# A change to a kernel

A Trainium2 kernel in raw Bass. Each change is traced through the code before it is run; then its result is given, and at the end why.

## The inputs

From the reference program:

~~~python
D_MODEL = 1024
BATCH = 1
SEQ = 256
DEPTH = 2
N_A_LAYERS = (DEPTH + 1) // 2
N_B_LAYERS = DEPTH // 2
DIFF_HEAD_DIM = 64
DIFF_V_DIM = 2 * DIFF_HEAD_DIM
DIFF_HEADS = D_MODEL // DIFF_V_DIM
MOBA_HEAD_DIM = 64
MOBA_HEADS = D_MODEL // MOBA_HEAD_DIM
MOBA_BLOCK = 256
MOBA_TOPK = 3
D_FF = 4 * D_MODEL
REL_BUCKETS = 32
REL_MAX_DIST = 128
REL_HEADS = 2 * DIFF_HEADS
Q_BLOCK = 128
DEEPNORM_ALPHA = (2 * DEPTH) ** 0.25
DEEPNORM_BETA = (8 * DEPTH) ** -0.25
LN_EPS = 1e-5
N_MIXERS = 2
N_HEADS = 16
HEAD_DIM = 64
ATTN_WIDTH = N_HEADS * HEAD_DIM
NSA_KV_GROUPS = 4
NSA_Q_PER_GROUP = N_HEADS // NSA_KV_GROUPS
CMP_BLOCK = 32
CMP_STRIDE = 16
CMP_HIDDEN = 2 * HEAD_DIM
SLC_BLOCK = 64
SLC_TOPK = 16
WINDOW = 512
FORCE_SCORE = 1.0e4
NSA_IN_COLS = ATTN_WIDTH + 6 * NSA_KV_GROUPS * HEAD_DIM + 3 * N_HEADS
FOX_IN_COLS = 3 * ATTN_WIDTH + N_HEADS
FOX_F_BIAS_INIT = 3.0
ROPE_THETA = 10000.0
PEER_HEADS = 8
PEER_N_KEYS = 128
PEER_N_EXPERTS = PEER_N_KEYS * PEER_N_KEYS
def setup_inputs(seed=0):
    out = dict(first_inputs(seed))
    for name, value in second_inputs(seed + 1).items():
        if name != "x":
            out[name + "_2"] = value
    return out
def setup_inputs(seed=0):
    import zlib
    import numpy as np
    out = dict(_drawn_inputs(seed))
    spreads = {}
    factors = {'lam_a': 8.0,
     'subln_a': 8.0,
     'l0_attn_norm_2': 6.565,
     'l0_cmp_pe_k_2': 8.0,
     'l0_cmp_pe_v_2': 8.0,
     'l0_ffn_norm_2': 8.0,
     'l0_peer_wq_2': 3.946,
     'l0_peer_keys_2': 3.954,
     'l0_peer_u_2': 4.386,
     'l0_peer_v_2': 3.958,
     'l1_attn_norm_2': 6.081,
     'l1_f_bias_2': 4.15,
     'l1_ffn_norm_2': 8.0,
     'l1_peer_wq_2': 4.276,
     'l1_peer_keys_2': 4.287,
     'l1_peer_u_2': 4.701,
     'l1_peer_v_2': 4.228,
     'final_norm_2': 2.791}
    for name, (base, spread) in spreads.items():
        noise = np.random.default_rng([zlib.crc32(name.encode()), seed]).standard_normal(out[name].shape)
        drawn = base * np.exp(spread * noise) if base else spread * noise
        out[name] = __import__('jax').numpy.asarray(drawn.astype(out[name].dtype))
    for name, factor in factors.items():
        out[name] = (out[name] * factor).astype(out[name].dtype)
    return out
~~~

## The kernel

This version passes the check below. Parts that the changes do not touch are left out, as marked.

~~~python
from contextlib import ExitStack
import math
import numpy as np
import concourse.bass as bass
from concourse import mybir
F32 = mybir.dt.float32
F32R = mybir.dt.float32r
U32 = mybir.dt.uint32
ALU = mybir.AluOpType
ACT = mybir.ActivationFunctionType
AX = mybir.AxisListType
P = 128
SEQ = 256
TILES = SEQ // P
D = 1024
KT = D // P
# ... lines 17 to 19 left out
HD = 64
HEADS = 16
# ... lines 22 to 26 left out
NEG = -1.0e30
# ... lines 28 to 39 left out
MLP_CH = D_FF // NC
ROUTED_AT = P_HEADS + 2
PCOLS = 3 * D
LINE = 384
SEQUENCE = (["in0"] * 6 + ["out0"] * 2 + ["mlp0"] * 16 + ["in1"] * 6 + ["out1"] * 2 + ["mlp1"] * 16
            + ["nsa"] * 5 + ["cmp"] * 4 + ["nsa_out"] * 2 + ["wq0"] * 4
            + ["fox"] * 6 + ["fox_out"] * 2 + ["wq1"] * 4)
N_PANELS = len(SEQUENCE)
FIRST = {name: SEQUENCE.index(name) for name in SEQUENCE}
SPLIT = {name: FIRST[name] - (SEQUENCE.count("cmp") if FIRST[name] > FIRST["cmp"] else 0) for name in SEQUENCE}
CHUNKS = 4
# ... lines 51 to 68 left out
def shape_constants():
    c = np.zeros((P, C_COLS), np.float32)
    def put(name, a):
        at, w = C_AT[name]
# ... lines 73 to 76 left out
    first = np.where(q[None, :] <= q[:, None], 0.0, NEG)
# ... lines 78 to 93 left out
    rel = SEQ - 1 - np.arange(LINE)
# ... lines 95 to 106 left out
WIDTH = {"in0": 6, "out0": 2, "in1": 6, "out1": 2, "nsa": 5, "nsa_out": 2, "wq0": 4, "fox": 6, "fox_out": 2,
         "wq1": 4}
def schedule():
# ... lines 110 to 117 left out
    for layer in range(2):
        s += [("turn", "h"), ("dense", f"in{layer}")]
        if layer == 0:
            s += [("lambda", None)]
        s += [("attend", layer)]
        if layer == 0:
            s += [("head_sums", None), ("roots", 16), ("head_apply", None)]
        s += [("turn", "o"), ("dense", f"out{layer}")] + layer_norm("proj")
        s += [("turn", "h"), ("mlp", layer)] + layer_norm("mlp")
    s += rms_norm(None) + [("turn", "xn"), ("dense", "nsa"), ("rotate", None), ("compress", None), ("widen", None),
                           ("place", None), ("placed", None), ("attend", 2), ("attend", 3), ("cmp_max", None),
                           ("cmp_exp", None), ("cmp_norm", None), ("cmp_turn", None), ("cmp_turned", None),
                           ("cmp_out", None), ("cmp_add", None), ("turn", "o"), ("dense", "nsa_out")]
    s += experts(0)
    s += rms_norm(None) + [("turn", "xn"), ("dense", "fox"), ("forget_in", None), ("forget_log", None),
                           ("forget_out", None), ("attend", 4), ("turn", "o"), ("dense", "fox_out")]
# ... lines 134 to 144 stand in the diff
          probe=None):
    lines_dram = nc.dram_tensor("bias_lines", (HEADS, P, LINE), F32).ap()
    with ExitStack() as ctx:
        def sb(name, shape, dt=F32):
            return ctx.enter_context(nc.sbuf_tensor(name, shape, dt))
        def sem(name):
            return ctx.enter_context(nc.semaphore(name))
        h = sb("h", [P, TILES, D])
        gain = sb("gain", [P, 2, 2 * D])
        xn = sb("xn", [P, TILES, D])
        o = sb("o", [P, TILES, D])
# ... lines 156 to 160 left out
        stat = sb("stat", [P, 64])
# ... lines 162 to 180 left out
        xT = sb("xT", [P, KT, SEQ], F32R)
        hT = sb("hT", [P, 2, 4, SEQ], F32R)
        sb("between", [P, TILES * PCOLS - 2 * 4 * SEQ + HI_AT])
        ring_hi = sb("ring_hi", [P, 2, PANEL], F32R)
        xT_lo = sb("xT_lo", [P, KT, SEQ], F32R)
        ps = ctx.enter_context(nc.psum_tensor("ps", [P, 8, NC], F32))
# ... lines 187 to 192 left out
        ident = const("ident")
# ... lines 194 to 217 left out
        S = [z(2, S_COLS) for _ in range(2)]
# ... lines 219 to 260 left out
        urow = [z(D) for _ in range(RING)]
        vrow = [z(D) for _ in range(RING)]
        diag = [z(P) for _ in range(RING)]
# ... lines 264 to 272 left out
        keys_landed = sem("keys_landed")
        out_landed = sem("out_landed")
# ... lines 275 to 280 stand in the diff
        proj_ready = sem("proj_ready")
        proj_read = sem("proj_read")
# ... lines 283 to 338 left out
        def _(sp):
# ... lines 340 to 342 left out
            pairs = N_PANELS // 2
            with sp.Fori(1, pairs) as i:
# ... lines 345 to 347 left out
            for n in range(2 * pairs, N_PANELS):
# ... lines 349 to 351 left out
        def _(pe):
            phase = Phases(pe)
            mm, tr = nc.tensor.matmul, nc.tensor.transpose
            def panel(first, i2, u):
# ... lines 356 to 368 stand in the diff
                mm(out, a, d, start=False, stop=False)
# ... lines 370 to 398 stand in the diff
                        for n, a in enumerate(tokens(k, t)):
                            mm(ps[:, 4 + t, 0:cols], a.bitcast(F32), w[:, k * cols:(k + 1) * cols],
                               start=k == 0 and n == 0, stop=k == KT - 1 and n == 1)
            def attend(call):
                base = PAIRS * call
                vcol, kind = VALUES[call], KIND[call]
                def turn_qk(i, u):
# ... lines 406 to 408 left out
                    for j in range(2):
                        for t in range(TILES):
                            at = j * SEQ + t * P
                            last = tr(ps[:, u, at:at + P], stage[u][:, t, j, :], ident)
# ... lines 413 to 465 left out
                with pe.Fori(0, PAIRS // 2 - 1) as i:
# ... lines 467 to 469 left out
                        values(i, u)
                        scores(i + 1, u)
# ... lines 472 to 485 stand in the diff
                            last = three(ps[:, 4 + t, :], tokens(k, t),
                                         [a[:, k * NC:(k + 1) * NC] for a in parts], k == 0, k == KT - 1)
                        if t == 0:
                            last.then_inc(up_done, 1)
                    last.then_inc(panel_used, 1)
                def turn_hidden(j):
                    pe.wait_ge(hid_ready, j + (base + 1))
                    for k in range(4):
                        for t in range(TILES):
                            at = (k % 2) * SEQ + t * P
                            last = tr(ps[:, 6 + k // 2, at:at + P], hb[:, t, k * P:(k + 1) * P], ident)
                    last.then_inc(hidt_done, 1)
                def down(j, rel, i=0, start=False, stop=False):
                    slot = (first + rel) % 2
                    parts = ring_hi[:, slot, :], ring_lo[:, slot, :]
                    pe.wait_ge(hidt_ready, j + (base + 1))
                    for k in range(4):
                        split_step(rel, i, k)
                        for t in range(TILES):
                            for n in range(2):
                                at = k * D + n * NC
                                last = three(ps[:, 2 * t + n, :],
# ... lines 508 to 514 stand in the diff
                with pe.Fori(1, MLP_CH - 1) as j:
                    turn_hidden(j)
                    up(1, j)
                    down(j, 2, j)
                turn_hidden(MLP_CH - 1)
                down(MLP_CH - 1, 2 * MLP_CH - 1, stop=True)
            def compress():
                first = FIRST["cmp"]
                with pe.Fori(0, 2) as i:
                    def turn_one(g):
# ... lines 525 to 528 left out
                        for t in range(TILES):
                            last = tr(ps[:, u, t * P:(t + 1) * P], cstage[u][:, t, :], ident)
# ... lines 531 to 575 left out
            def expert_out(tile):
# ... lines 577 to 580 left out
                with pe.Fori(0, SLOTS // RING) as j:
                    for s in range(RING):
                        pe.wait_ge(v_landed[s], j * 16 + 16 * (tile * (SLOTS // RING) + 1))
                        pe.wait_ge(diag_ready, j * RING + (tile * SLOTS + s + 1))
                        for c in range(2):
                            last = mm(ps[:, banks[c], :], diag[s], vrow[s][:, c * NC:(c + 1) * NC],
                                      start=False, stop=False)
# ... lines 588 to 601 stand in the diff
                    if arg == "fox":
                        narrow(sw("wf"), HEADS)
# ... lines 604 to 610 stand in the diff
                    place()
                elif step == "cmp_turn":
                    for t in range(TILES):
                        for c in range(2):
                            at = (t * 2 + c) * P
                            tr(ps[:, 0, at:at + P], cmp_s[:, t, 8 * c:8 * c + 8, :], ident)
# ... lines 617 to 620 left out
                elif step == "keys":
                    key_scores(arg)
                elif step == "experts":
                    for t in range(TILES):
                        expert_out(TILES * arg + t)
# ... lines 626 to 632 stand in the diff
            copy, f = nc.scalar.copy, nc.scalar.activation
            def load_gain(norm):
                row, rows = GAIN_ROWS[norm]
                src = bass.AP(gains.tensor, row * D, [[0, P], [1, rows * D]])
                act.dma_start(gain[:, norm % 2, 0:rows * D], src).then_inc(gain_landed, 16)
            def upper(first, rel, i4=0, steps=range(CHUNKS)):
                slot = (first + rel) % 2
                act.wait_ge(landed[slot], i4 * 8 + 16 * ((first + rel) // 2 + 1))
                for c in steps:
# ... lines 642 to 652 stand in the diff
                        if t == 0:
                            apart(act, (proj_ready, i * 2 + (done + u + 1)))
                        else:
                            if more:
                                upper(first, u + 1, i * 2)
# ... lines 658 to 664 stand in the diff
                        for u in range(2):
                            one(i, u)
                else:
                    for n in range(2 * pairs):
                        one(n // 2, n % 2)
                for n in range(2 * pairs, count):
                    one(n // 2, n % 2, more=n + 1 < count)
            def attend(call):
                base = PAIRS * call
                def evict_qk(i, u):
# ... lines 675 to 677 left out
                    copy(qkT[u], ps[:, u, :].rearrange("p (a b) -> p a b", a=2)).then_inc(qk_ready, 1)
# ... lines 679 to 688 left out
                def evict_pt(i, u):
# ... lines 690 to 692 left out
                    copy(PT[u], ps[:, 4:6, 0:S_COLS]).then_inc(pt_ready, 1)
# ... lines 694 to 705 left out
            def mlp(layer):
                base, first = MLP_CH * layer, FIRST[f"mlp{layer}"]
                def relu(t, j, rel):
                    if t == 0:
                        act.wait_ge(up_done, j + (base + 1))
                    else:
                        act.wait_ge(panel_used, rel + (first + 1))
                    f(hb[:, t, :], ps[:, 4 + t, :], ACT.Relu)
                def square():
                    act.drain()
                    f(hb, hb, ACT.Square).then_inc(hid_ready, 1)
                def evict_hidden(j):
# ... lines 718 to 724 stand in the diff
                square()
                with act.Fori(0, MLP_CH - 1) as j:
                    evict_hidden(j)
                    relu(0, j + 1, j * 2 + 1)
                    upper(first, 2, j * 2)
                    relu(1, j + 1, j * 2 + 1)
                    square()
                    upper(first, 3, j * 2)
                evict_hidden(MLP_CH - 1)
            def key_scores(call):
                base = P_HEADS * call
                with act.Fori(0, P_HEADS // 2) as i:
                    for u in range(2):
# ... lines 738 to 740 left out
                        copy(qT[u], ps[:, u, :].rearrange("p (a b c) -> p a b c", a=2, b=TILES)).then_inc(k_tready, 1)
                        act.wait_ge(k_read, n + (AHEAD - 1))
                        act.wait_ge(k_sdone, n + (AHEAD + 1))
                        copy(over(ks_second[:, bass.ds(i * (4 * N_KEYS) + 2 * u * N_KEYS, 2 * N_KEYS)],
                                  [[N_KEYS, 2], [1, N_KEYS]]),
# ... lines 746 to 752 stand in the diff
                    act.dma_start(xn[:, 0, 0:2 * LINE], line_consts).then_inc(first_loaded, 16)
                    act.dma_start(lam_row[:, :], bass.AP(lam.tensor, 0, [[0, P], [1, 4 * HD]])).then_inc(first_loaded, 16)
                    act.wait_ge(first_loaded, 16 * 5)
                elif step == "turn":
                    evict_turned(turns)
                    turns += 1
                elif step == "dense":
                    if arg in ("wq0", "wq1"):
                        act.dma_start(keysT.rearrange("p a b -> p (a b)"), keys[int(arg[2])]).then_inc(keys_landed, 16)
                    if arg == "in0":
                        load_gain(0)
                        f(stat[:, 60:62], stat[:, 60:62], ACT.Exp)
                    evict_proj(FIRST[arg], WIDTH[arg], done)
                    done += WIDTH[arg]
                    if arg in ("wq0", "wq1"):
                        act.wait_ge(keys_landed, 16 * (int(arg[2]) + 1))
# ... lines 769 to 772 left out
                elif step == "roots":
                    f(stat[:, 0:arg], stat[:, 16:16 + arg], ACT.Sqrt)
                    if arg == TILES:
                        norms += 1
                        act.wait_ge(gain_landed, 16 * norms)
# ... lines 778 to 797 left out
                elif step == "experts":
                    groups = SLOTS // RING
                    def gelus(tile, first, last):
                        with act.Fori(first, last) as j:
# ... lines 802 to 806 left out
                    first, second = TILES * arg, TILES * arg + 1
                    gate_exps(first)
                    gelus(first, 0, ROUTED_AT)
                    gate_exps(second)
                    gelus(first, ROUTED_AT, groups)
                    gelus(second, 0, groups)
# ... lines 813 to 819 stand in the diff
            v = nc.vector
            def inverse_roots(n):
                r, x, y = (stat[:, k:k + n] for k in (0, 16, 32))
                v.reciprocal(y, r)
                dve.drain()
                v.tensor_tensor(r, y, y, ALU.mult)
                dve.drain()
                v.tensor_tensor(r, r, x, ALU.mult)
                dve.drain()
                v.tensor_scalar(r, r, -0.5, 1.5, ALU.mult, ALU.add)
                dve.drain()
                v.tensor_tensor(r, r, y, ALU.mult)
                dve.drain()
            def residual_norm_sums(source):
                for t in range(TILES):
                    for n in range(2):
                        a = h[:, t, n * NC:(n + 1) * NC]
                        b = pj[:, t, n * NC:(n + 1) * NC] if source == "proj" else ps[:, 2 * t + n, :]
                        v.scalar_tensor_tensor(out=a, in0=a, scalar=ALPHA, in1=b, op0=ALU.mult, op1=ALU.add)
# ... lines 839 to 842 left out
                dve.drain()
                for t in range(TILES):
# ... lines 845 to 860 stand in the diff
                    dve.drain()
                for t in range(TILES):
                    v.tensor_tensor_reduce(out=o[:, t, :], in0=h[:, t, :], in1=h[:, t, :], scale=1.0, scalar=0.0,
# ... lines 864 to 874 stand in the diff
                    p = i * 2 + (base + u)
                    apart(dve, (pt_done, p + (AHEAD - 1)), (s_done, p + (AHEAD + 1)))
# ... lines 877 to 884 left out
                    v.scalar_tensor_tensor(out=S[u], in0=ps[:, 2:4, 0:S_COLS], scalar=SCALE, in1=b,
                                           op0=ALU.mult, op1=ALU.add).then_inc(s_read, 1)
# ... lines 887 to 890 left out
                def finish(i, u):
# ... lines 892 to 905 left out
                    if kind == "diff":
# ... lines 907 to 910 left out
                        v.tensor_tensor(o[:, :, bass.ds(at, P)], over(otmp[u], [[P, TILES], [1, P]]),
                                        over(otmp[u][:, 2 * P:4 * P], [[P, TILES], [1, P]]), ALU.add).then_inc(o_read, 1)
                        return
                    src = over(ps[:, 6 + u, :], [[P, TILES], [HD, 2], [1, HD]])
                    w = over(fac[u][:, :], [[2, TILES], [1, 2], [0, HD]])
                    dst = over(o[:, 0, bass.ds(at, P)], [[D, TILES], [HD, 2], [1, HD]])
                    if kind == "window":
# ... lines 918 to 920 left out
                        v.tensor_tensor(dst, dst, prod, ALU.add).then_inc(o_read, 1)
                    else:
                        v.tensor_tensor(dst, src, w, ALU.mult).then_inc(o_read, 1)
# ... lines 924 to 931 left out
            def lower(name, rel, i2=0, steps=range(CHUNKS)):
                slot = (FIRST[name] + rel) % 2
                for c in steps:
                    dve.wait_ge(hi_ready, i2 * CHUNKS + (CHUNKS * (SPLIT[name] + rel) + c + 1))
                    at = slice(c * CH, (c + 1) * CH)
                    v.tensor_tensor(ring_lo[:, slot, at], ring[:, slot, at], ring_hi[:, slot, at].bitcast(F32),
                                    ALU.subtract).then_inc(lo_ready, 1)
            def mlp(layer):
                base, name = MLP_CH * layer, f"mlp{layer}"
                def lower_hidden(j):
# ... lines 942 to 948 stand in the diff
                    lower(name, 2, j * 2)
# ... lines 950 to 956 stand in the diff
                        for u in range(2):
                            lower(name, u, i * 2)
                elif WIDTH[name] >= 4:
                    for u in range(2):
# ... lines 961 to 973 stand in the diff
                cos, sin, sin2 = (const(c)[:, bass.ds(tile * HD + k, HD - k)]
                                  for c, k in (("rcos", 0), ("rsin", 0), ("rsin", half)))
                done = 0
                adds = []
                for at, dims in columns:
# ... lines 979 to 981 left out
                    def put(k, lo, w):
                        return over(buf[k][:, done + lo:done + lo + w], flat + [[1, w]])
                    def cols(lo, w):
                        return over(pj[:, at_tile, at + lo:at + lo + w], dims + [[1, w]])
                    v.tensor_tensor(put(0, 0, HD), cols(0, HD), over(cos, same + [[1, HD]]), ALU.mult)
                    v.tensor_tensor(put(1, 0, half), cols(half, half), over(sin, same + [[1, half]]), ALU.mult)
                    v.tensor_tensor(put(1, half, half), cols(0, half), over(sin2, same + [[1, half]]), ALU.mult)
# ... lines 989 to 993 left out
            def compress():
# ... lines 995 to 997 left out
                with dve.Fori(0, 2) as i:
                    for g in range(GROUPS):
# ... lines 1000 to 1007 left out
                        v.tensor_tensor(blk[u][:, :, 0:N_CMP], over(T2[u], [[2, CMP_KT], [CMP_STRIDE, N_CMP]]),
                                        over(pe_at, [[1, CMP_KT], [0, N_CMP]]), ALU.add).then_inc(c_blk, 1)
# ... lines 1010 to 1067 left out
            def choose_second_half(t):
                pick_keys(1)
                v.scalar_tensor_tensor(out=experts[:, t, :], in0=pick[:, 0], scalar=float(N_KEYS), in1=pick[:, 1],
                                       op0=ALU.mult, op1=ALU.add).then_inc(routed, 1)
                v.tensor_copy(pos_f[:, 0, 0:P_HEADS], over(best, [[TOPK, P_HEADS]]))
                dve.drain()
                v.tensor_tensor(best, best, over(pos_f[:, 0], [[1, P_HEADS], [0, TOPK]]), ALU.subtract)                    .then_inc(logits_ready, 1)
# ... lines 1075 to 1083 left out
            def group_in(tile, j):
                t, groups = tile % TILES, SLOTS // RING
                for s in range(RING):
                    dve.wait_ge(u_landed[s], j * 16 + 16 * (tile * groups + 1))
                    v.tensor_tensor_reduce(out=urow[s], in0=urow[s], in1=xn[:, t, :], scale=1.0, scalar=0.0,
                                           op0=ALU.mult, op1=ALU.add, accum_out=hdot[:, s:s + 1]).then_inc(u_used, 1)
# ... lines 1090 to 1093 left out
                for s in range(RING):
                    v.tensor_scalar(diag[s], ident, wslot[:, s:s + 1], None, ALU.mult).then_inc(diag_ready, 1)
                dve.drain()
            def expert_layer(layer):
                first, second = TILES * layer, TILES * layer + 1
# ... lines 1099 to 1101 left out
                gate_norm(first)
                with dve.Fori(0, P_HEADS) as j:
                    v.tensor_copy(ks1, over(ks_second[:, bass.ds(j * (2 * N_KEYS), 2 * N_KEYS)],
                                            [[N_KEYS, 2], [1, N_KEYS]]))
                    group_in(first, j)
# ... lines 1107 to 1109 left out
                group_in(first, P_HEADS)
                choose_second_half(1)
                group_in(first, P_HEADS + 1)
                gate_norm(second)
                with dve.Fori(ROUTED_AT, groups) as j:
                    group_in(first, j)
# ... lines 1116 to 1122 stand in the diff
                        v.memset(stat[:, 0:1], 0.0).then_inc(s, AHEAD)
                        dve.drain()
                    for s, n in ((proj_read, 2 * AHEAD), (u_used, RING), (v_used, 2 * RING)):
                        v.memset(stat[:, 0:1], 0.0).then_inc(s, n)
                        dve.drain()
                elif step == "lines":
                    for k in range(2):
                        a = lam_row[:, 2 * k * HD:(2 * k + 1) * HD]
                        v.tensor_tensor_reduce(out=a, in0=a, in1=lam_row[:, (2 * k + 1) * HD:(2 * k + 2) * HD],
                                               scale=1.0, scalar=0.0, op0=ALU.mult, op1=ALU.add,
                                               accum_out=stat[:, 60 + k:61 + k])
                    dve.wait_ge(line_done, 1)
                    v.tensor_tensor(lines, ps[0:HEADS, 0, 0:LINE], linemask, ALU.add).then_inc(lines_ready, 1)
                elif step == "lambda":
                    v.tensor_tensor(stat[:, 62:63], stat[:, 61:62], stat[:, 60:61], ALU.subtract)
                    dve.drain()
                    v.tensor_scalar(stat[:, 62:63], stat[:, 62:63], -LAM_INIT, None, ALU.add)
                elif step == "attend":
                    attend(arg)
                elif step == "head_sums":
                    sq = pj[:, :, 0:D]
                    v.tensor_tensor(sq, o[:, :, :], o[:, :, :], ALU.mult)
                    dve.drain()
                    v.tensor_reduce(over(stat[:, 0:16], [[8, TILES], [1, 8]]),
                                    over(pj[:, 0, :], [[PCOLS, TILES], [2 * HD, 8], [1, 2 * HD]]), AX.X, ALU.add)
                    dve.drain()
                    v.tensor_scalar(stat[:, 16:32], stat[:, 0:16], 1.0 / (2 * HD), LN_EPS, ALU.mult, ALU.add)
                elif step == "head_apply":
                    inverse_roots(16)
                    v.tensor_scalar(stat[:, 0:16], stat[:, 0:16], 1.0 - LAM_INIT, None, ALU.mult)
                    dve.drain()
                    heads = over(o[:, 0, :], [[2 * HD, 16], [1, 2 * HD]])
                    v.tensor_tensor(heads, heads, over(stat[:, 0:16], [[1, 16], [0, 2 * HD]]), ALU.mult)
# ... lines 1156 to 1175 stand in the diff
                    for t in range(TILES):
                        rotate(t, [r[:, t * GROUPS * HD:] for r in rot], (D, [[HD, GROUPS]]))
                elif step == "compress":
                    compress()
                elif step == "widen":
# ... lines 1181 to 1183 left out
                elif step == "placed":
                    v.tensor_copy(kcT, ps[:, 0, 0:GROUPS * CW].rearrange("p (a b) -> p a b", a=GROUPS))
                    for g in range(GROUPS):
                        c, k = g // 2, (g % 2) * PER_GROUP
                        v.tensor_tensor(bd[:, c, k:k + PER_GROUP, :],
                                        over(ps[:, 1, g * HD:(g + 1) * HD], [[0, PER_GROUP], [1, HD]]),
                                        over(const("bdmask")[:, k:k + PER_GROUP], [[1, PER_GROUP], [0, HD]]), ALU.mult)
# ... lines 1191 to 1219 left out
                elif step == "forget_in":
                    v.tensor_tensor(zf[:, 0], ps[:, 4:6, 0:HEADS], over(fb_row[:, :], [[0, TILES], [1, HEADS]]), ALU.add)
                    dve.drain()
                    v.tensor_scalar(zf[:, 1], zf[:, 0], -1.0, None, ALU.mult)
                    dve.drain()
                    v.tensor_tensor(zf[:, 1], zf[:, 0], zf[:, 1], ALU.max)
                elif step == "forget_out":
                    v.tensor_scalar(zf[:, 0], zf[:, 0], 0.0, None, ALU.min)
                    dve.drain()
                    v.tensor_tensor(zf[:, 0], zf[:, 1], zf[:, 0], ALU.subtract)
                    dve.drain()
                    v.tensor_scalar(logf8[:, :, :], zf[:, 0], 1.0 / SCALE, None, ALU.mult)
                elif step == "keys":
                    rank_first(arg)
                elif step == "experts":
                    expert_layer(arg)
# ... lines 1236 to 1242 stand in the diff
            g = nc.gpsimd
            def stage_pairs(call):
                base, kind = PAIRS * call, KIND[call]
                with pool.Fori(0, PAIRS // 2) as i:
                    for u in range(2):
# ... lines 1248 to 1255 left out
                        if kind in ("selected", "window"):
                            at = i * HD + (D + (2 if kind == "selected" else 4) * GROUPS * HD)
# ... lines 1258 to 1262 left out
            def gather(tile):
# ... lines 1264 to 1266 left out
                with pool.Fori(0, groups // 2) as i:
                    for b in range(2):
# ... lines 1269 to 1273 left out
                        for table, rows, used, there, first in ((tu, urow, u_used, u_landed, 1),
                                                                (tv, vrow, v_used, v_landed, RING + 1)):
                            for s in range(RING):
                                apart(pool, (used, n * RING + (s + first)))
# ... lines 1278 to 1284 stand in the diff
                    for slot in range(2):
                        pool.wait_ge(landed[slot], 16)
                    pool.wait_ge(lines_ready, 1)
                    pool.dma_start(lines_dram, over(lines, [[0, P], [1, LINE]])).then_inc(lines_out, 16)
                    pool.wait_ge(lines_out, 16)
                    later = bass.AP(lines_dram.tensor, P - 1, [[LINE - 1, P], [P * LINE, HEADS], [1, SEQ]])
                    early = bass.AP(lines_dram.tensor, 2 * P - 1, [[LINE - 1, P], [P * LINE, HEADS], [1, P]])
                    pool.dma_start(bias[:, :, P:S_COLS], later).then_inc(lines_in, 16)
                    pool.dma_start(bias[:, :, 0:P], early).then_inc(lines_in, 16)
                    pool.dma_start(smallw[:, :], small).then_inc(loaded, 16)
                    for dst, src, n in ((subln_row, subln, 2 * HD), (fb_row, fbias, HEADS)):
                        pool.dma_start(dst[:, :], bass.AP(src.tensor, 0, [[0, P], [1, n]])).then_inc(loaded, 16)
# ... lines 1297 to 1300 left out
                elif step == "compress":
                    with pool.Fori(0, 2) as i:
                        for k in range(GROUPS):
# ... lines 1304 to 1306 left out
                            g.tensor_copy(over(cstage[u], [[P, TILES], [HD, 2], [1, HD]]),
                                          over(pj[:, 0, bass.ds(i * (GROUPS * HD) + (D + k * HD), HD)],
                                               [[PCOLS, TILES], [0, 2], [1, HD]])).then_inc(c_staged, 1)
                elif step == "keys":
                    base = P_HEADS * arg
                    with pool.Fori(0, P_HEADS // 2) as i:
                        for u in range(2):
                            n = i * 2 + (base + u)
                            apart(pool, (k_tdone, n + (AHEAD - 1)))
                            g.tensor_copy(qs[u], pj[:, :, bass.ds(i * (4 * P) + u * 2 * P, 2 * P)]).then_inc(k_staged, 1)
# ... lines 1317 to 1323 stand in the diff
    a = {k: np.ascontiguousarray(np.asarray(v)) for k, v in inputs.items()}
    def panels_of(w, step=NC):
        r, c = w.shape
        return w.reshape(r // P, P, c // step, step).transpose(2, 1, 0, 3).reshape(c // step, P, -1)
    def down_of(w):
        return w.reshape(MLP_CH, 4, P, D).transpose(0, 2, 1, 3).reshape(MLP_CH, P, -1)
# ... lines 1330 to 1333 left out
    for layer in range(2):
        if layer == 0:
# ... lines 1336 to 1338 left out
        up, down = panels_of(a["w_up"][layer]), down_of(a["w_down"][layer])
# ... lines 1340 to 1377 left out
~~~

## The check

Each version is built for the chip and then run in the instruction-level simulator with its race detector on. The run must end, and the outputs must be finite and agree with the reference within bounds. A version can fail by a data race, a semaphore race, a deadlock, NaN or inf, wrong values, a read of memory that it has not written, or a refusal by the build. The simulator fills memory that was never written with NaN and refuses most reads of bytes that still belong to an earlier tile.

## Change 1, to the kernel above

~~~diff
--- before.py
+++ after.py
@@ -134,11 +134,15 @@
     s += experts(1)
     return s + rms_norm(None) + [("store", None)]
 SCHEDULE = schedule()
-BUSY = {"ln_sums": 3, "ln_apply": 5, "rms_sums": 3, "rms_apply": 2, "widen": 2, "placed": 5, "forget_in": 1,
+BUSY = {"ln_sums": 3, "ln_apply": 2, "rms_sums": 3, "rms_apply": 2, "widen": 2, "placed": 5, "forget_in": 1,
         "forget_log": 1, "forget_out": 1, "head_sums": 1, "head_apply": 3, "cmp_max": 1, "cmp_exp": 1,
         "cmp_norm": 3}
 NEXT = [name if kind == "dense" else f"mlp{name}" for (step, _), (kind, name) in zip(SCHEDULE, SCHEDULE[1:])
         if step == "turn"]
+NORMED = [before.endswith("_apply") and before != "head_apply"
+          for (before, _), (step, _) in zip(SCHEDULE, SCHEDULE[1:]) if step == "turn"]
+MEETS = [step != "turn" and not (step in ("ln_apply", "rms_apply") and after == "turn")
+         for (step, _), (after, _) in zip(SCHEDULE, SCHEDULE[1:] + [("", None)])]
 def over(base, dims):
     return bass.AP(base.tensor, base.offset, [list(base.ap[0])] + [list(d) for d in dims])
 def build(nc, x, panels, gains, consts, line_consts, rel_bias, lam, subln, small, fbias, keys, u0, v0, u1, v1, out,
@@ -275,6 +279,8 @@
         line_done = sem("line_done")
         xt_done = sem("xt_done")
         xt_hi = sem("xt_hi")
+        xt_ready = sem("xt_ready")
+        normed = sem("normed")
         hi_ready = sem("hi_ready")
         lo_ready = sem("lo_ready")
         hidt_hi = sem("hidt_hi")
@@ -356,13 +362,16 @@
                 n = first + u
                 pe.wait_ge(landed[n % 2], 16 * (n // 2 + 1) + i2 * 8)
                 return ring[:, n % 2, :]
-            def transposed(src):
+            def transposed(src, t):
+                if NORMED[turns]:
+                    pe.wait_ge(normed, TILES * sum(NORMED[:turns]) + t + 1)
                 for kt in range(KT):
-                    for t in range(TILES):
-                        at = (kt % 2) * SEQ + t * P
-                        last = tr(ps[:, 4 + kt // 2, at:at + P], src[:, t, kt * P:(kt + 1) * P], ident)
-                    if kt % 2:
+                    at = (kt % 4) * P
+                    last = tr(ps[:, 4 + 2 * t + kt // 4, at:at + P], src[:, t, kt * P:(kt + 1) * P], ident)
+                    if kt % 4 == 3:
                         last.then_inc(xt_done, 1)
+            def turned(t):
+                pe.wait_ge(xt_ready, 2 * TILES * turns + 2 * t + 2)
             def three(out, lhs, rhs, start, stop):
                 (a, b), (c, d) = lhs, rhs
                 mm(out, b, c, start=start, stop=False)
@@ -370,29 +379,35 @@
                 return mm(out, a, c, start=False, stop=stop)
             def tokens(k, t):
                 return [a[:, k, t * P:(t + 1) * P] for a in (xT, xT_lo)]
-            def project(first, split, count, done):
-                def one(i2, u):
+            def project(first, split, count, done, between):
+                def one(i2, u, between=None):
                     slot = (first + u) % 2
                     parts = ring_hi[:, slot, :], ring_lo[:, slot, :]
                     pe.wait_ge(proj_read, i2 * 2 + (2 * (done + u) + 2))
                     for t in range(TILES):
+                        if between is not None:
+                            if t > 0:
+                                between(t)
+                            turned(t)
                         for k in range(KT):
                             if t == 0 and k % (KT // CHUNKS) == 0:
                                 pe.wait_ge(lo_ready, i2 * CHUNKS + (CHUNKS * (split + u) + k * CHUNKS // KT + 1))
-                            last = three(ps[:, 2 * u + t, :], tokens(k, t),
+                            last = three(ps[:, 2 * (u % 2) + t, :], tokens(k, t),
                                          [a[:, k * NC:(k + 1) * NC] for a in parts], k == 0, k == KT - 1)
                         if t == 0:
                             last.then_inc(proj_ready, 1)
                     last.then_inc(panel_used, 1)
-                if count >= 4:
-                    with pe.Fori(0, count // 2) as i:
-                        for u in range(2):
+                one(0, 0, between)
+                pairs = (count - 1) // 2
+                if pairs > 1:
+                    with pe.Fori(0, pairs) as i:
+                        for u in (1, 2):
                             one(i * 2, u)
                 else:
-                    for u in range(2):
+                    for u in range(1, 2 * pairs + 1):
                         one(0, u)
-                if count % 2:
-                    one(count - 1, 0)
+                if count % 2 == 0:
+                    one(count - 2, 1)
             def narrow(w, cols):
                 for t in range(TILES):
                     for k in range(KT):
@@ -472,14 +487,18 @@
                 for u in range(2):
                     turn_p(PAIRS // 2 - 1, u)
                     values(PAIRS // 2 - 1, u)
-            def mlp(layer):
+            def mlp(layer, between):
                 base, first = MLP_CH * layer, FIRST[f"mlp{layer}"]
                 def split_step(rel, i, c):
                     pe.wait_ge(lo_ready, i * (2 * CHUNKS) + (CHUNKS * (SPLIT[f"mlp{layer}"] + rel) + c + 1))
-                def up(rel, i=0):
+                def up(rel, i=0, between=None):
                     slot = (first + rel) % 2
                     parts = ring_hi[:, slot, :], ring_lo[:, slot, :]
                     for t in range(TILES):
+                        if between is not None:
+                            if t > 0:
+                                between(t)
+                            turned(t)
                         for k in range(KT):
                             if t == 0 and k % (KT // CHUNKS) == 0:
                                 split_step(rel, i, k * CHUNKS // KT)
@@ -508,7 +527,7 @@
                                              [hT[:, a, k, t * P:(t + 1) * P] for a in range(2)],
                                              [a[:, at:at + NC] for a in parts], start and k == 0, stop and k == 3)
                     last.then_inc(panel_used, 1)
-                up(0)
+                up(0, between=between)
                 turn_hidden(0)
                 up(1)
                 down(0, 2, start=True)
@@ -588,14 +607,16 @@
                         last.then_inc(v_used, 1)
                 for c in banks:
                     mm(ps[:, c, :], zero[:, :], any_row, start=False, stop=True)
-            done = 0
-            for step, arg in SCHEDULE:
+            done, turns = 0, -1
+            for meets, (step, arg) in zip(MEETS, SCHEDULE):
                 if step == "lines":
                     mm(ps[0:HEADS, 0, 0:LINE], rb[:, :], onehot, start=True, stop=True).then_inc(line_done, 1)
                 elif step == "turn":
-                    transposed({"h": h, "xn": xn, "o": o}[arg])
+                    turns += 1
+                    source = {"h": h, "xn": xn, "o": o}[arg]
+                    transposed(source, 0)
                 elif step == "dense":
-                    project(FIRST[arg], SPLIT[arg], WIDTH[arg], done)
+                    project(FIRST[arg], SPLIT[arg], WIDTH[arg], done, lambda t: transposed(source, t))
                     done += WIDTH[arg]
                     if arg == "nsa":
                         narrow(sw("wgate"), 3 * HEADS)
@@ -604,7 +625,7 @@
                 elif step == "attend":
                     attend(arg)
                 elif step == "mlp":
-                    mlp(arg)
+                    mlp(arg, lambda t: transposed(source, t))
                 elif step == "compress":
                     compress()
                 elif step == "place":
@@ -626,7 +647,8 @@
                 if step in BUSY:
                     for _ in range(BUSY[step]):
                         mm(ps[:, 7, :], zero[:, :], const("upto"), start=True, stop=True)
-                phase()
+                if meets:
+                    phase()
         @block.scalar
         def _(act):
             phase = Phases(act)
@@ -642,11 +664,16 @@
                     copy(ring_hi[:, slot, c * CH:(c + 1) * CH],
                          ring[:, slot, c * CH:(c + 1) * CH]).then_inc(hi_ready, 1)
             def evict_turned(call):
-                upper(FIRST[NEXT[call]], 0, steps=[0])
-                for b in range(KT // 2):
-                    act.wait_ge(xt_done, 4 * call + b + 1)
-                    copy(xT[:, 2 * b:2 * b + 2, :],
-                         ps[:, 4 + b, :].rearrange("p (a b) -> p a b", a=2)).then_inc(xt_hi, 1)
+                first = FIRST[NEXT[call]]
+                early = CHUNKS if NORMED[call] else 1
+                upper(first, 0, steps=range(early))
+                for t in range(TILES):
+                    for b in range(2):
+                        act.wait_ge(xt_done, 2 * TILES * call + 2 * t + b + 1)
+                        copy(xT[:, 4 * b:4 * b + 4, t * P:(t + 1) * P],
+                             ps[:, 4 + 2 * t + b, :].rearrange("p (a b) -> p a b", a=4)).then_inc(xt_hi, 1)
+                    if t == 0:
+                        upper(first, 0, steps=range(early, CHUNKS))
             def evict_proj(first, count, done):
                 def one(i, u, more=True):
                     for t in range(TILES):
@@ -658,7 +685,6 @@
                             apart(act, (panel_used, i * 2 + (first + u + 1)))
                         copy(pj[:, t, bass.ds(i * (2 * NC) + u * NC, NC)],
                              ps[:, 2 * u + t, :]).then_inc(proj_read, 1)
-                upper(first, 0, steps=range(1, CHUNKS))
                 pairs = (count - 1) // 2
                 if pairs > 1:
                     with act.Fori(0, pairs) as i:
@@ -718,7 +744,6 @@
                     act.wait_ge(hidt_done, j + (base + 1))
                     copy(hT[:, 0], ps[:, 6:8, :].rearrange("p a (b c) -> p (a b) c", b=2))\
                         .then_inc(hidt_hi, 1)
-                upper(first, 0, steps=range(1, CHUNKS))
                 relu(0, 0, 0)
                 upper(first, 1)
                 relu(1, 0, 0)
@@ -746,7 +771,7 @@
                              over(ps[:, 2 + u, N_KEYS:], [[TILES * N_KEYS, 2], [1, N_KEYS]]))
                         copy(ks[u], over(ps[:, 2 + u, :], [[TILES * N_KEYS, 2], [1, N_KEYS]])).then_inc(k_sready, 1)
             turns, norms, done = 0, 0, 0
-            for step, arg in SCHEDULE:
+            for meets, (step, arg) in zip(MEETS, SCHEDULE):
                 if step == "setup":
                     act.dma_start(cst[:, :], consts).then_inc(first_loaded, 16)
                     act.dma_start(rb[:, :], rel_bias).then_inc(first_loaded, 16)
@@ -813,7 +838,8 @@
                 elif step == "store":
                     act.dma_start(out.rearrange("(t p) d -> p t d", p=P), xn[:, :, :]).then_inc(out_landed, 16)
                     act.wait_ge(out_landed, 16)
-                phase()
+                if meets:
+                    phase()
         @block.vector
         def _(dve):
             phase = Phases(dve)
@@ -845,16 +871,13 @@
                     v.bn_aggr(stat[:, 48 + 2 * t:50 + 2 * t], bstat[:, t, :, :].rearrange("p a b -> p (a b)"))
                 dve.drain()
                 v.tensor_scalar(stat[:, 16:18], over(stat[:, 49:50], [[2, 2]]), LN_EPS, None, ALU.add)
-            def layer_norm_apply(norm):
-                inverse_roots(TILES)
-                for t in range(TILES):
-                    v.tensor_scalar(h[:, t, :], h[:, t, :], stat[:, 48 + 2 * t:49 + 2 * t], stat[:, t:t + 1],
-                                    ALU.subtract, ALU.mult)
-                g = gain[:, norm % 2, :]
-                dve.drain()
-                v.tensor_tensor(h[:, :, :], h[:, :, :], over(g, [[0, TILES], [1, D]]), ALU.mult)
-                dve.drain()
-                v.tensor_tensor(h[:, :, :], h[:, :, :], over(g[:, D:2 * D], [[0, TILES], [1, D]]), ALU.add)
+            def layer_norm_apply(norm, t):
+                g, b = (gain[:, norm % 2, k * D:(k + 1) * D] for k in range(2))
+                v.scalar_tensor_tensor(out=h[:, t, :], in0=h[:, t, :], scalar=stat[:, 48 + 2 * t:49 + 2 * t], in1=g,
+                                       op0=ALU.subtract, op1=ALU.mult)
+                dve.drain()
+                return v.scalar_tensor_tensor(out=h[:, t, :], in0=h[:, t, :], scalar=stat[:, t:t + 1], in1=b,
+                                              op0=ALU.mult, op1=ALU.add)
             def rms_sums(source):
                 if source == "proj":
                     v.tensor_tensor(h[:, :, :], h[:, :, :], pj[:, :, 0:D], ALU.add)
@@ -864,11 +887,9 @@
                                            op0=ALU.mult, op1=ALU.add, accum_out=stat[:, t:t + 1])
                 dve.drain()
                 v.tensor_scalar(stat[:, 16:18], stat[:, 0:2], 1.0 / D, RMS_EPS, ALU.mult, ALU.add)
-            def rms_apply(norm):
-                inverse_roots(TILES)
-                for t in range(TILES):
-                    v.scalar_tensor_tensor(out=xn[:, t, :], in0=h[:, t, :], scalar=stat[:, t:t + 1],
-                                           in1=gain[:, norm % 2, 0:D], op0=ALU.mult, op1=ALU.mult)
+            def rms_apply(norm, t):
+                return v.scalar_tensor_tensor(out=xn[:, t, :], in0=h[:, t, :], scalar=stat[:, t:t + 1],
+                                              in1=gain[:, norm % 2, 0:D], op0=ALU.mult, op1=ALU.mult)
             def attend(call):
                 base, kind = PAIRS * call, KIND[call]
                 def soften(i, u):
@@ -942,7 +963,6 @@
                     dve.wait_ge(hidt_hi, j + (base + 1))
                     v.tensor_tensor(hT[:, 1], ps[:, 6:8, :].rearrange("p a (b c) -> p (a b) c", b=2),
                                     hT[:, 0].bitcast(F32), ALU.subtract).then_inc(hidt_ready, 1)
-                lower(name, 0, steps=range(1, CHUNKS))
                 lower(name, 1)
                 with dve.Fori(0, MLP_CH - 1) as j:
                     lower_hidden(j)
@@ -950,7 +970,6 @@
                     lower(name, 3, j * 2)
                 lower_hidden(MLP_CH - 1)
             def dense(name):
-                lower(name, 0, steps=range(1, CHUNKS))
                 lower(name, 1)
                 if WIDTH[name] >= 6:
                     with dve.Fori(1, WIDTH[name] // 2) as i:
@@ -961,13 +980,20 @@
                         lower(name, 2 + u)
                 if WIDTH[name] % 2:
                     lower(name, WIDTH[name] - 1)
-            def lower_turned(call):
-                lower(NEXT[call], 0, steps=[0])
-                for b in range(KT // 2):
-                    dve.wait_ge(xt_hi, 4 * call + b + 1)
-                    k = slice(2 * b, 2 * b + 2)
-                    v.tensor_tensor(xT_lo[:, k, :], ps[:, 4 + b, :].rearrange("p (a b) -> p a b", a=2),
-                                    xT[:, k, :].bitcast(F32), ALU.subtract)
+            def lower_turned(call, apply):
+                for t in range(TILES):
+                    if apply is not None:
+                        apply(t)
+                    if t == 0:
+                        lower(NEXT[call], 0, steps=[0])
+                    for b in range(2):
+                        dve.wait_ge(xt_hi, 2 * TILES * call + 2 * t + b + 1)
+                        k = slice(4 * b, 4 * b + 4)
+                        v.tensor_tensor(xT_lo[:, k, t * P:(t + 1) * P],
+                                        ps[:, 4 + 2 * t + b, :].rearrange("p (a b) -> p a b", a=4),
+                                        xT[:, k, t * P:(t + 1) * P].bitcast(F32), ALU.subtract).then_inc(xt_ready, 1)
+                    if t == 0:
+                        lower(NEXT[call], 0, steps=range(1, CHUNKS))
             def rotate(tile, buf, *columns):
                 half = HD // 2
                 at_tile = bass.ds(tile, 1)
@@ -1116,7 +1142,7 @@
                 with dve.Fori(0, groups) as j:
                     group_in(second, j)
             norms, turns = 0, 0
-            for step, arg in SCHEDULE:
+            for meets, (step, arg) in zip(MEETS, SCHEDULE):
                 if step == "setup":
                     v.memset(zero[:, :], 0.0)
                     for s in PRIMED:
@@ -1156,20 +1182,23 @@
                     dve.drain()
                     v.tensor_tensor(heads, heads, over(subln_row[:, :], [[0, 16], [1, 2 * HD]]), ALU.mult)
                 elif step == "turn":
-                    lower_turned(turns)
+                    lower_turned(turns, apply if NORMED[turns] else None)
                     turns += 1
                 elif step == "dense":
                     dense(arg)
                 elif step == "ln_sums":
                     residual_norm_sums(arg)
-                elif step == "ln_apply":
-                    layer_norm_apply(norms)
+                elif step in ("ln_apply", "rms_apply"):
+                    inverse_roots(TILES)
+                    norm_apply, norm = (layer_norm_apply if step == "ln_apply" else rms_apply), norms
                     norms += 1
+                    def apply(t):
+                        norm_apply(norm, t).then_inc(normed, 1)
+                    if meets:
+                        for t in range(TILES):
+                            apply(t)
                 elif step == "rms_sums":
                     rms_sums(arg)
-                elif step == "rms_apply":
-                    rms_apply(norms)
-                    norms += 1
                 elif step == "mlp":
                     mlp(arg)
                 elif step == "rotate":
@@ -1236,7 +1265,8 @@
                 elif step == "fold":
                     v.tensor_tensor(over(h[:, :, :], [[NC, 2 * TILES], [1, NC]]), ps[:, 0:2 * TILES, :],
                                     over(h[:, :, :], [[NC, 2 * TILES], [1, NC]]), ALU.add)
-                phase()
+                if meets:
+                    phase()
         @block.gpsimd
         def _(pool):
             phase = Phases(pool)
@@ -1278,7 +1308,7 @@
                                 g.indirect_dma_start(out=rows[s], out_offset=None, in_=table,
                                                      in_offset=bass.IndirectOffsetOnAxis(ap=idx[b][:, s:s + 1], axis=0))\
                                     .then_inc(there[s], 16)
-            for step, arg in SCHEDULE:
+            for meets, (step, arg) in zip(MEETS, SCHEDULE):
                 if step == "attend":
                     stage_pairs(arg)
                 elif step == "dense" and arg == "in0":
@@ -1317,7 +1347,8 @@
                 elif step == "experts":
                     for t in range(TILES):
                         gather(TILES * arg + t)
-                phase()
+                if meets:
+                    phase()
 def kernel(**inputs):
     import concourse.bacc as bacc
     from concourse.bass_utils import run_bass_kernel_spmd
~~~

### Trace

1. Hunks, in the diff's order.
   - BUSY["ln_apply"] goes from 5 to 2. NORMED has one flag per "turn". MEETS has one flag per step.
   - New semaphores: xt_ready and normed.
   - PE `transposed(src, t)` does one token tile, into banks 4,5 (t=0) or 6,7 (t=1). It may wait on normed. `turned(t)` waits on xt_ready.
   - `project` peels panel 0, with a hook between its two tiles. Later panels use banks `2 * (u % 2) + t`.
   - PE `mlp`/`up` take the same hook.
   - PE loop: turns starts at -1, and phase() is called only if meets.
   - ACT `evict_turned` goes by tile and takes in panel 0's upper chunks. `evict_proj` and `mlp` lose them.
   - DVE: norm applies go by tile and return the instruction. `lower_turned` calls apply and increments xt_ready. `dense` and `mlp` lose the panel 0 chunks. ln_apply/rms_apply become one branch that increments normed.
   - All engines skip phase() by MEETS.

2. Are the skipped phases the same on each engine? MEETS is one module-level list zipped with SCHEDULE in all four loops (PE, ACT, DVE, Pool), so the phase counts match. A "turn", and an ln_apply or rms_apply directly before a turn, no longer meet. Ordering across those steps now rests on xt_done, xt_hi, xt_ready, normed, hi_ready and lo_ready.

3. Panel 0 handshake: can it deadlock?
   - PE transposes tile 0 and increments xt_done at kt=3 and kt=7. ACT waits for 4*call+1 and 4*call+2 and copies banks 4 and 5.
   - DVE waits on xt_hi with the same numbers, subtracts, and increments xt_ready to 4*call+2. `turned(0)` waits for `2 * TILES * turns + 2`, the same number.
   - PE then needs lo_ready for chunks 1 to 4. ACT does its remaining uppers at `if t == 0`, and DVE its remaining lowers at `if t == 0`, both before tile 1.
   - PE then runs `between(1)`, giving xt_done 4*call+3 and 4*call+4.
   - The chain goes forward only, so there is no cycle.

4. Panel order in `project`.
   - For count 6: one(0,0), pairs=2, the loop gives u=1,2 at i2=0 and 2 (panels 1 to 4), then one(4,1) for panel 5. Banks run 0/1, 2/3, 0/1, 2/3, 0/1, 2/3.
   - For count 5: pairs=2 covers panels 1 to 4, with no tail.
   - For count 4: pairs=1, panels 1 and 2 are unrolled, then one(2,1) for panel 3.
   - For count 2: pairs=0, then one(0,1).
   - The proj_read threshold at i2=2, u=1 is 4+2(done+1)+2 = 2(done+3)+2, correct for panel 3. The landed numbers were not in this loop before, and lo_ready follows i2+u.

5. Bank conflicts in mlp's first panel. `up` writes bank 4 for t=0 after `turned(0)`, when ACT and DVE have both finished banks 4 and 5. Transposes of tile 1 go to 6,7. `turned(1)` precedes the t=1 matmuls into bank 5. `turn_hidden(0)` uses 6,7 after `turned(1)` has covered their readers.

6. Arithmetic of layer_norm_apply: (h - mean)*g, drain, then times the root plus b. This equals the old ((h-mean)*root)*g+b. Operands are SBUF tensors with [P,1] scalars, legal on VectorE. A drain follows inverse_roots' last op.

7. Does normed match the PE's threshold? The wait is `pe.wait_ge(normed, TILES * sum(NORMED[:turns]) + t + 1)`. It counts only applies that stand right before a turn. The increment is `norm_apply(norm, t).then_inc(normed, 1)`, unconditional, and also run under `if meets: for t in range(TILES): apply(t)`. An apply that is not followed by a turn therefore adds 2 that the threshold does not count. Does the schedule have one before the last turn?

8. Listing from the printed schedule:
   - turn 0 (h, layer 0): not after a norm, False.
   - turn 1 (o): after head_apply, False.
   - layer_norm("proj"), then turn 2 (h): True; threshold 0+1, normed ends at 2.
   - layer_norm("mlp"), then turn 3 (h, layer 1): True; thresholds 3 and 4, normed ends at 4.
   - turn 4 (o): after attend, False.
   - layer_norm("proj"), then turn 5 (h): True; thresholds 5 and 6, normed ends at 6.
   - `("mlp", layer)] + layer_norm("mlp")` ends layer 1, and next comes `s += rms_norm(None) + [("turn", "xn"), ...`. This ln_apply is followed by the RMS norm's first step, not by a turn. Its MEETS is True, so DVE applies both tiles at once and normed becomes 8.
   - turn 6 (xn): True, sum(NORMED[:6]) = 3, thresholds 7 and 8.
   
   The body of layer_norm is left out, but ln_apply is its apply step and the turn after it in layer 0 is what NORMED exists for.

9. Consequence at turn 6. normed is already 8 when the rms_norm begins. The rms_apply before the turn does not meet. After the meeting at "roots", PE issues two zero matmuls into bank 7, finds normed ≥ 7 true, and starts `tr(..., src[:, 0, kt*P:...], ident)` on xn. Meanwhile DVE is in inverse_roots (five ops with drains) and only later, in the turn step, writes `out=xn[:, t, :]`. Does anything else order them? xt_ready and xt_hi come after the transposes, and DVE waits for no PE count before apply(0). So PE's read of xn tile 0 and DVE's write of it are unordered. The tile 1 wait, 8, is also already met, but `between(1)` comes after `turned(0)`, which follows DVE's tile 0 work only; apply(1) comes later in DVE's queue, after the remaining lowers, so that pair is unordered too.

10. Other effects of the same slip. Later turns that follow a norm inherit the lead of 2: for each, both waits are met one norm early. In values, PE would transpose old xn; the printed writer of those bytes before this is the line_consts load into `xn[:, 0, 0:2 * LINE]`, which leaves columns 768 and up of tile 0 without a printed writer. NaN or stale numbers could follow, though whether hidden lines use xn as scratch is not printed.

11. Is the wait itself a semaphore race? Only DVE increments normed, in its own order, and value 7 is always reached by the same increment. The wait is well defined but too weak, so the fault shows as a data race on xn.

12. Weighing. The handshake, panel order and banks hold. The normed count is certain to be 2 too low a threshold from turn 6 on, for every schedule of the engines. The forecast is a data race on SBUF xn between the DVE rms_apply and PE's transposes at the turn before "nsa"; NaN or an unwritten read is the second possibility.

Verdict before the run: it fails with a data race (chance of passing: 4 in 100).

### Result

The version failed with a data race.

~~~text
RaceCondition: Single-core race (core 0)
WRITE(xn) without proper synchronization with prior op READ(xn) which is PE instruction #2879, but this WRITE is only synchronized with PE instructions through #2876.
Prior Instruction I-2093 :  PE Matmult wait:S[normed]>=7 out=[dt.float32@ps_set+2048:[[4096, 128], [1, 128]]] in=[dt.float32@cst_set:[[1368, 128], [1, 128]], dt.float32@xn_set:[[2048, 128], [1, 128]]] start_tensor_calc=True stop_tensor_calc=True is_transpose=True tile_size=(128, 128) tile_position=(0, 0) 
Current Instruction I-6907 : DVE TensorScalarPtr out=[dt.float32@xn_set:[[2048, 128], [1, 1024]]] in=[dt.float32@h_set:[[2048, 128], [1, 1024]], dt.float32@stat_set:[[64, 128], [1, 1]], dt.float32@gain_set:[[4096, 128], [1, 1024]]] op0=AluOpType.mult reverse0=False op1=AluOpType.mult reverse1=False apply_transpose=False is_tensor_scalar_addr=False is_scalar_tensor_tensor=True is_tensor_tensor_scan=False negate_second_output=False  update:S[normed]++1
~~~

## Trying a fix

Steps 8 and 9 found it: `wait:S[normed]>=7` is turn 6's tile 0 transpose reading `xn`, and the DVE TensorScalarPtr is `rms_apply`. The unconditional increment set it off. An apply that meets must leave `normed` alone; `NORMED` already counts only the others.

~~~diff
--- before.py
+++ after.py
@@ -1197,5 +1197,5 @@
                     if meets:
                         for t in range(TILES):
-                            apply(t)
+                            norm_apply(norm, t)
                 elif step == "rms_sums":
                     rms_sums(arg)
~~~

`normed` stands at 6 before turn 6, so waits 7 and 8 are met only by that turn's own two applies, and later turns keep the same count. Applies that meet, including the one likely before "store", rely on `phase()`, as the old code did. The remaining risk is a second fault past turn 6, such as in the panel loops of widths 5 and 4; their bank and threshold arithmetic recounts correctly. Chance of passing: 88 in 100.

The patched version passed the check.

The pass confirms that the uncounted increments were the fault; it was not run on a chip. The patch cures it: the PE's wait now holds for the tile's own `rms_apply`, and no order beyond that is added. No overlap or part of the change is given up. Counting every apply in the PE's formula in `transposed` would be another place. The forecast guesses at left-out lines where it says "likely".

## Why change 1 failed

A counting semaphore protects a read only if the awaited value cannot be reached before the increment that follows the producer's write. An earlier increment that the consumer's formula does not count lets the value be reached too soon. That follows from the code's own counts and from the Trainium skill's architecture page: engines run in parallel and only semaphores order them. The earlier kernel called `phase()` after every step, so apply and turn were kept apart. Change 1 removed that meeting and its wait was already met, so a chip can transpose the old `xn`; this was not run on one.

The trace in hindsight. Step 7 raised the uncounted increments, and steps 8 and 9 decided it; those three hold. Step 8 rested on left-out lines (the bodies of `layer_norm` and `rms_norm`, and what precedes turn 0); the message's `>=7` confirms its sum of 3. Step 9's tile 1 pair and step 10's later turns have the same cause. The patched version removes both, since its count has no lead. Step 10's NaN or stale data is not settled: the run stopped at the race.

To carry over. When phase barriers between a producer and a consumer step are replaced by a counting semaphore, list every call that increments it, including calls on the path that keeps the barrier, and compare the total with the consumer's formula at each wait.
